# A change to a kernel

A Trainium2 kernel in Tile. Each change is traced through the code before it is run; then its result is given, and at the end why.

## The inputs

From the reference program:

~~~python
D_MODEL = 1024
BATCH = 1
SEQ = 512
DEPTH = 2
N_A = DEPTH // 2
N_B = DEPTH - N_A
EPS = 1e-6
D_FF = ((8 * D_MODEL + 3 * 256 - 1) // (3 * 256)) * 256
SSM_EXPAND = 2
D_INNER = SSM_EXPAND * D_MODEL
SSM_HEADDIM = 64
SSM_HEADS = D_INNER // SSM_HEADDIM
SSM_STATE = 128
SSM_GROUPS = 4
SSM_HPG = SSM_HEADS // SSM_GROUPS
CONV_W = 4
SSD_CHUNK = 256
D_XBC = D_INNER + 2 * SSM_GROUPS * SSM_STATE
D_SSM_IN = D_INNER + D_XBC + SSM_HEADS
NSA_HEADS = 16
NSA_KV_HEADS = 4
NSA_GROUP = NSA_HEADS // NSA_KV_HEADS
NSA_HEAD_DIM = 64
CMP_BLOCK = 32
CMP_STRIDE = 16
CMP_HIDDEN = 256
SEL_BLOCK = 64
N_SEL = 16
WINDOW = 512
Q_BLOCK = 128
N_BRANCH = 3
D_NSA_Q = NSA_HEADS * NSA_HEAD_DIM + NSA_HEADS * N_BRANCH
D_KV = 6 * NSA_KV_HEADS * NSA_HEAD_DIM
ROPE_THETA = 500000.0
ROT_DIMS = NSA_HEAD_DIM // 4
kernel_name = "yoco_mamba2_nsa_hybrid"
~~~

The reference program's inputs, by name, type and shape:

~~~text
x: float32 [1, 512, 1024]
c: float32 [1, 1024]
mod_w: float32 [2, 1024, 6144]
mod_b: float32 [2, 6144]
norm_pre_mix: float32 [2, 1024]
norm_post_mix: float32 [2, 1024]
norm_pre_ffn: float32 [2, 1024]
norm_post_ffn: float32 [2, 1024]
ffn_w_in: float32 [2, 1024, 5632]
ffn_w_out: float32 [2, 2816, 1024]
ssm_w_in: float32 [1, 1024, 5152]
ssm_conv_w: float32 [1, 4, 3072]
ssm_conv_b: float32 [1, 3072]
ssm_dt_bias: float32 [1, 32]
ssm_a_log: float32 [1, 32]
ssm_d: float32 [1, 32]
ssm_norm: float32 [1, 2048]
ssm_w_out: float32 [1, 2048, 1024]
kv_norm: float32 [1024]
kv_mod_w: float32 [1024, 2048]
kv_mod_b: float32 [2048]
w_kv: float32 [1024, 1536]
cmp_pos_k: float32 [32, 64]
cmp_w1_k: float32 [2048, 256]
cmp_w2_k: float32 [256, 64]
cmp_pos_v: float32 [32, 64]
cmp_w1_v: float32 [2048, 256]
cmp_w2_v: float32 [256, 64]
nsa_w_q: float32 [1, 1024, 1072]
nsa_w_o: float32 [1, 1024, 1024]
~~~

## The kernel

This version passes the check below. Parts that the changes do not touch are left out, as marked.

~~~python
from contextlib import ExitStack
import numpy as np
import concourse.bass as bass
import concourse.tile as tile
from concourse import mybir
from concourse._compat import with_exitstack
F32 = mybir.dt.float32
F32R = mybir.dt.float32r
BF16 = mybir.dt.bfloat16
I32 = mybir.dt.int32
AF = mybir.ActivationFunctionType
OP = mybir.AluOpType
AX = mybir.AxisListType
P = 128
S = 512
D = 1024
DFF = 2816
KD = D // P
KF = DFF // P
DI = 2048
KI = DI // P
EPS = 1e-6
NEG = -1.0e30
N_ACC = 2
MODS_SSM = (0, 0, 0, 4, 8)
MODS_IN = (*range(40, 48), *range(96, 112), 48, 49)
MODS_OUT = tuple(range(50, 83))
MODS_KV = tuple(range(83, 96))
PLAIN = 5
FULL = [slice(0, S)]
HALVES = [slice(0, S // 2), slice(S // 2, S)]
def run(steps):
    for _ in steps:
        pass
class Weights:
    def __init__(self, kern, dram, start=0):
        self.kern, self.dram = kern, dram
        self.unit, self.skip, self.left = start // 8, start % 8, 0
        self.queue = []
    def prefetch(self):
        self.queue.append(self.kern.split_unit(self.dram[self.unit]))
        self.unit += 1
    def next(self, count=1):
        if self.left == 0:
            if not self.queue:
                self.prefetch()
            self.hi, self.lo = self.queue.pop(0)
            self.left, self.skip = 8 - self.skip, 0
        i = 8 - self.left
        self.left -= count
        assert self.left >= 0
        return (self.hi[:, i * P:(i + count) * P], self.lo[:, i * P:(i + count) * P])
    def held(self):
        assert self.left == 0
        hi, lo = self.kern.split_unit(self.dram[self.unit], held=True)
        self.unit += 1
        return [(hi[:, i * P:(i + 1) * P], lo[:, i * P:(i + 1) * P]) for i in range(8)]
class Late:
    def __init__(self, kern):
        self.kern, self.flat, self.made = kern, [], {}
    def add(self, x):
        self.flat.append(x)
    def __len__(self):
        return len(self.flat)
    def __getitem__(self, k):
        if k not in self.made:
            m = self.kern.big(dt=F32R)
            self.kern.split(m[:, 0], m[:, 1], self.flat[k])
            self.made[k] = (m[:, 0], m[:, 1])
        return self.made[k]
class Kernel:
    def __init__(self, ctx, tc, a):
        self.tc, self.nc, self.a = tc, tc.nc, a
        pool = lambda name, bufs=1, **kw: ctx.enter_context(tc.tile_pool(name=name, bufs=bufs, **kw))
        self.const = pool("const")
        self.rawp = pool("rawp", 4)
        self.wp = pool("wp", 6)
        self.t2 = pool("t2", 8)
        self.b4 = pool("b4", 33)
        self.small = pool("small", 2)
        self.psum = pool("psum", 3, space=bass.MemoryType.PSUM)
        self.dram = pool("dram", 1, space=bass.MemoryType.DRAM)
    def acc(self):
        return self.psum.tile([P, 512], F32, name="acc", bufs=N_ACC)
    def seg(self):
        return self.psum.tile([P, 512], F32, name="seg", bufs=6 - N_ACC)
    def banks(self, n, i=0):
        if n == 2:
            return [self.acc(), self.acc()] if i == 0 else [self.seg(), self.seg()]
        return [self.acc() for _ in range(min(n, N_ACC))] + [self.seg() for _ in range(n - N_ACC)]
    def mi(self):
        return self.psum.tile([P, 512], F32, name="mi", bufs=2)
    def tmp(self, shape=(P, 512), dt=F32):
        return self.t2.tile(list(shape), dt, name="t2")
    def big(self, shape=(P, 2, 512), dt=F32):
        return self.b4.tile(list(shape), dt, name="b4")
    def split(self, hi, lo, src, bias=None):
        nc = self.nc
        if bias is None:
            nc.scalar.activation(hi, src, AF.Copy)
            nc.vector.tensor_tensor(out=lo, in0=src, in1=hi.bitcast(F32), op=OP.subtract)
        else:
            nc.scalar.activation(hi, src, AF.Identity, bias=bias)
            nc.vector.scalar_tensor_tensor(out=lo, in0=src, scalar=bias, in1=hi.bitcast(F32),
                                           op0=OP.add, op1=OP.subtract)
    def split_unit(self, dram, held=False):
        nc = self.nc
        raw = self.rawp.tile([P, 1024], F32, name="raw")
        nc.sync.dma_start(raw, dram)
        if held:
            hi, lo = self.big((P, 1024), F32R), self.big((P, 1024), F32R)
        else:
            hi, lo = (self.wp.tile([P, 1024], F32R, name="w") for _ in range(2))
        self.split(hi, lo, raw)
        return hi, lo
    def mm3(self, ps, wh, wl, xh, xl, start, stop, more=False):
        nc = self.nc
        nc.tensor.matmul(ps, wh, xh, start=start, stop=False, skip_group_check=more)
        nc.tensor.matmul(ps, wh, xl, start=False, stop=False, skip_group_check=more)
        nc.tensor.matmul(ps, wl, xh, start=False, stop=stop, skip_group_check=more)
    def linear(self, weights, x, ps=None):
        ps = self.acc() if ps is None else ps
        for k, (xh, xl) in enumerate(x):
            wh, wl = weights.next()
            self.mm3(ps, wh, wl, xh, xl, k == 0, k == len(x) - 1)
        return ps
    def product(self, ps, x, w, start):
        for k in range(4):
            ks = slice(k * P, (k + 1) * P)
            self.mm3(ps, w[:, 0, ks], w[:, 1, ks], x[k][0], x[k][1], start and k == 0, k == 3, more=True)
    def factors(self, h, x, ks):
        nc = self.nc
        part = lambda k0, sl: [(h[k][0][:, sl], h[k][1][:, sl]) for k in range(k0 + ks, k0 + ks + 2)]
        for name, k0, sl in (("a11", 0, HALVES[0]), ("a12", 4, HALVES[0]), ("a22", 4, HALVES[1])):
            x.setdefault(name, []).extend(part(k0, sl))
# ... lines 136 to 145 left out
        def done(name, s):
            t = self.big((P, 2, 2, 256), F32R)
            self.split(t[:, 0], t[:, 1], s)
            x.setdefault(name, []).extend((t[:, 0, k], t[:, 1, k]) for k in range(2))
# ... lines 150 to 154 left out
    def rights(self, dram, i):
        nc = self.nc
        xr, yr = (self.rawp.tile([P, 1024], F32, name="raw") for _ in range(2))
        t2, t3, t4 = (self.st.tile([P, 512], F32, name="st") for _ in range(3))
# ... lines 159 to 161 left out
        nc.gpsimd.dma_start(xr[:, 512:1024], dram[i][:, 0:512], accum_op=OP.add)
        nc.gpsimd.dma_start(t3, dram[i + 1][:, 512:1024], accum_op=OP.add)
        b11, t1, b21, b22 = xr[:, 0:512], xr[:, 512:1024], yr[:, 0:512], yr[:, 512:1024]
        nc.gpsimd.tensor_tensor(out=t2, in0=b22, in1=t1, op=OP.add)
        nc.gpsimd.tensor_tensor(out=t4, in0=b21, in1=t2, op=OP.add)
        out = {}
        for name, src in (("b11", b11), ("b21", b21), ("t2", t2), ("t3", t3), ("t1", t1), ("b22", b22), ("t4", t4)):
            out[name] = (lambda src=src: self.split_half(src))
        return out
    def seven(self, dram, units, x, done, first):
        nc = self.nc
        late = None
        for i in list(units) + [None]:
            if i is not None:
                w = first if i == units[0] else self.rights(dram, i)
                one, two = self.acc(), self.seg()
                pa, pb = self.tmp(), self.tmp((P, 256))
                b1, b2, b3 = one[:, 0:256], two[:, 0:256], two[:, 256:512]
                self.product(b1, x["a11"], w["b11"](), True)
                nc.scalar.activation(pa[:, 0:256], b1, AF.Copy)
                self.product(b3, x["a12"], w["b21"](), True)
                nc.vector.tensor_tensor(out=pa[:, 0:256], in0=pa[:, 0:256], in1=b3, op=OP.add)
            if late is not None:
                j, lw, l1, l2, la, lb = late
                self.product(l1, x["s4"], lw["b22"](), False)
                self.product(l2, x["a22"], lw["t4"](), False)
                nc.vector.tensor_tensor(out=la[:, 256:512], in0=la[:, 256:512], in1=l2, op=OP.add)
                done(j, la, lb, l1)
                late = None
            if i is not None:
                self.product(b1, x["s2"], w["t2"](), False)
                nc.scalar.activation(pa[:, 256:512], b1, AF.Copy)
                self.product(b2, x["s3"], w["t3"](), True)
                self.product(b1, x["s1"], w["t1"](), False)
                nc.scalar.activation(pb, b1, AF.Copy)
                nc.vector.tensor_tensor(out=pb, in0=pb, in1=b2, op=OP.add)
                late = (i, w, b1, b2, pa, pb)
    def split_half(self, src):
        w = self.wp.tile([P, 2, 512], F32R, name="w")
        self.split(w[:, 0], w[:, 1], src)
        return w
    def linear_start(self, weights, x, count, parts):
        pss = self.banks(count)
        ws = [weights.held() for _ in range(count)]
        for sl in parts:
            for ps, w in zip(pss, ws):
                for k, (xh, xl) in enumerate(x):
                    self.mm3(ps[:, sl], w[k][0], w[k][1], xh[:, sl], xl[:, sl], k == 0, k == len(x) - 1)
        return pss
    def mod(self, n):
        nc = self.nc
        raw = self.rawp.tile([P, 1024], F32, name="raw")
        nc.sync.dma_start(raw, self.a["mod"][n])
        nc.vector.scalar_tensor_tensor(out=raw, in0=raw, scalar=1.0, in1=self.cs, op0=OP.mult, op1=OP.mult,
                                       accum_out=self.modc[:, n:n + 1])
        nc.vector.tensor_tensor(out=self.modc[:, n:n + 1], in0=self.modc[:, n:n + 1],
                                in1=self.col("mod_b", n), op=OP.add)
    def mod_cols(self, first):
        return self.modc[:, first:first + KD]
    def col(self, name, i=0, n=1):
        o = VEC[name][0] + i
        return self.vec[:, o:o + n]
    def scale_cols(self, gain, mod0, plus):
        o = self.const.tile([P, KD], F32, name=f"sc_{gain[0]}_{gain[1]}")
        self.nc.vector.scalar_tensor_tensor(out=o, in0=self.mod_cols(mod0), scalar=float(plus),
                                            in1=self.col(gain[0], gain[1], KD), op0=OP.add, op1=OP.mult)
        return o
    def rsqrt(self, sums, n):
        nc = self.nc
        w = sums.shape[-1]
        v = self.small.tile([P, 4], F32, name="v")[:, 0:w]
        nc.vector.tensor_scalar(v, sums, -0.5 / n, -0.5 * EPS, op0=OP.mult, op1=OP.add)
        y0 = self.small.tile([P, 4], I32, name="y0")[:, 0:w]
        nc.vector.tensor_scalar(y0, v.bitcast(I32), -0.5, 519526879.0, op0=OP.mult, op1=OP.add)
        y = y0.bitcast(F32)
        t = self.small.tile([P, 4], F32, name="t")[:, 0:w]
        for i in range(3):
            if w > 2:
                nc.vector.tensor_tensor(out=t, in0=y, in1=y, op=OP.mult)
                nc.vector.tensor_tensor(out=t, in0=t, in1=v, op=OP.mult)
            for j in range(w if w <= 2 else 0):
                nc.vector.scalar_tensor_tensor(out=t[:, j:j + 1], in0=y[:, j:j + 1], scalar=y[:, j:j + 1],
                                               in1=v[:, j:j + 1], op0=OP.mult, op1=OP.mult)
            y2 = self.small.tile([P, 4], F32, name="y2")[:, 0:w]
            nc.vector.scalar_tensor_tensor(out=y2, in0=t, scalar=1.5, in1=y, op0=OP.add, op1=OP.mult)
            y = y2
        return y
    def rstd(self, sums, n):
        nc = self.nc
        ps = self.mi()
        for t in range(4):
            nc.tensor.matmul(ps[:, t:t + 1], sums[:, t * P:(t + 1) * P], self.ones[:, 0:1], start=True, stop=True)
        y = self.rsqrt(ps[:, 0:4], n)
        ps = self.mi()
        for t in range(4):
            nc.tensor.transpose(ps[:, t * P:(t + 1) * P], y[:, t:t + 1].to_broadcast([P, P]), self.ident)
        return ps
    def unit_rows(self, x, out):
        nc = self.nc
        n = len(x)
        s = self.small.tile([P, 4], F32, name="sx", bufs=4)[:, 0:n]
        for t in range(n):
            if t % 2 and n > 2:
                nc.vector.scalar_tensor_tensor(out=out[t], in0=x[t], scalar=1.0, in1=x[t], op0=OP.mult, op1=OP.mult,
                                               accum_out=s[:, t:t + 1])
            else:
                nc.scalar.activation(out[t], x[t], AF.Square, accum_out=s[:, t:t + 1])
        rs = self.rsqrt(s, D)
        for t in range(n):
            if t % 2:
                nc.scalar.activation(out[t], x[t], AF.Copy, scale=rs[:, t:t + 1])
            else:
                nc.vector.tensor_scalar(out[t], x[t], rs[:, t:t + 1], None, op0=OP.mult)
    def turned(self, xn, k, count=1):
        ps = self.mi()
        n = len(xn)
        for j in range(count):
            for t in range(n):
                at = (j * n + t) * P
                self.nc.tensor.transpose(ps[:, at:at + P], xn[t][:, (k + j) * P:(k + j + 1) * P], self.ident)
        return [ps[:, j * n * P:(j + 1) * n * P] for j in range(count)]
    def modulate(self, h, src, scale, shift, k, sl):
        nc = self.nc
        u = self.tmp((P, sl.stop - sl.start))
        if k % 2:
            nc.vector.tensor_scalar(u, src, scale[:, k:k + 1], shift[:, k:k + 1], op0=OP.mult, op1=OP.add)
        else:
            nc.scalar.activation(u, src, AF.Identity, scale=scale[:, k:k + 1], bias=shift[:, k:k + 1])
        self.split(h[k][0][:, sl], h[k][1][:, sl], u)
    def rows(self, cols):
        nc = self.nc
        o = self.big((P, D))
        for i in range(2):
            ps = self.mi()
            for j in range(4):
                nc.tensor.transpose(ps[:, j * P:(j + 1) * P], cols[:, 4 * i + j:4 * i + j + 1].to_broadcast([P, P]),
                                    self.ident)
            nc.scalar.activation(o[:, i * 512:(i + 1) * 512], ps, AF.Copy)
        return o
    def pairs(self, n):
        out = []
        for _ in range(n):
            t = self.big(dt=F32R)
            out.append((t[:, 0], t[:, 1]))
        return out
    def mm3_rows(self, ps, x, t, wh, wl, start, stop):
        nc = self.nc
        ts = slice(t * P, (t + 1) * P)
        nc.tensor.matmul(ps, x[0][:, ts], wh, start=start, stop=False)
        nc.tensor.matmul(ps, x[0][:, ts], wl, start=False, stop=False)
        nc.tensor.matmul(ps, x[1][:, ts], wh, start=False, stop=stop)
    def project_out(self, dram, x, x_src, gain, x_dst, first=None, after=None, mods=(), held=()):
        nc = self.nc
        nk = len(x)
        row = self.rows(gain)
        sq = self.small.tile([P, 2, 4], F32, name="sq")
        yg = [None] * 4
        def evacuate(ps, t, c):
            junk = self.tmp()
            nc.scalar.activation(junk, ps, AF.Square, accum_out=sq[:, c, t:t + 1])
            if yg[t] is None:
                yg[t] = self.big((P, D))
            cs = slice(512 * c, 512 * c + 512)
            nc.vector.tensor_tensor(out=yg[t][:, cs], in0=ps, in1=row[:, cs], op=OP.mult)
        cols = [0, 1]
        if first is not None:
            cols = [1]
            weights = Weights(self, dram)
            pss = first
            for k in range(nk):
                wh, wl = weights.next(4)
                for t in range(4):
                    self.mm3_rows(pss[t], x[k], t, wh, wl, k == 0, k == nk - 1)
                if k < len(mods):
                    self.mod(mods[k])
            mods = mods[nk:]
            for t in range(4):
                evacuate(pss[t], t, 0)
        xin = self.load_x(x_src)
        held = list(held)
        for i in range(2):
            if first is not None:
                weights = Weights(self, dram, 4 * nk)
            elif i == 0:
                held += [self.split_unit(dram[k], held=True) for k in range(len(held), nk)]
            ts = [2 * i, 2 * i + 1]
            pss = self.banks(2, i) if first is not None else self.banks(4, i)
            apart = nk if held else 6
            kept = []
            for k in range(nk):
                for ci, c in enumerate(cols):
                    if held:
                        wh, wl = (w[:, 512 * c:512 * c + 512] for w in held[k])
                    else:
                        wh, wl = weights.next(4)
                    if k >= nk - apart:
                        kept.append((k, ci, wh, wl))
                        continue
                    for t in ts:
                        self.mm3_rows(pss[2 * ci + t - ts[0]], x[k], t, wh, wl, k == 0, k == nk - 1)
                if mods and i and k % 2 == 0:
                    self.mod(mods[0])
                    mods = mods[1:]
            for t in ts:
                for k, ci, wh, wl in kept:
                    self.mm3_rows(pss[2 * ci + t - ts[0]], x[k], t, wh, wl, k == 0, k == nk - 1)
                for ci, c in enumerate(cols):
                    evacuate(pss[2 * ci + t - ts[0]], t, c)
            for part in ([t] for t in ts) if after is None else [ts]:
                lo, hi = part[0], part[-1] + 1
                s = self.small.tile([P, 2], F32, name="s")[:, 0:hi - lo]
                nc.vector.tensor_tensor(out=s, in0=sq[:, 0, lo:hi], in1=sq[:, 1, lo:hi], op=OP.add)
                rs = self.rsqrt(s, D)
                for t in part:
                    for cs in [slice(0, D)] if after is not None else [slice(0, 512), slice(512, D)]:
                        nc.vector.scalar_tensor_tensor(out=xin[t][:, cs], in0=yg[t][:, cs], scalar=rs[:, t - lo:t - lo + 1],
                                                       in1=xin[t][:, cs], op0=OP.mult, op1=OP.add)
                        nc.sync.dma_start(x_dst[t][:, cs], xin[t][:, cs])
            if after is not None:
                xn = [yg[t] for t in ts]
                self.unit_rows([xin[t] for t in ts], xn)
                after(xn, HALVES[i])
    def constants(self, places, name):
        t = self.big((P, sum(n for _, n in places.values())))
        self.nc.sync.dma_start(t, self.a[name])
        return lambda key: t[:, places[key][0]:places[key][0] + places[key][1]]
    def load_x(self, src):
        out = []
        for t in range(4):
            out.append(self.big((P, D)))
            self.nc.sync.dma_start(out[t], src[t])
        return out
    def x_scratch(self, name):
        return self.dram.tile([4, P, D], F32, name=name)
    def run(self, out):
        nc = self.nc
        a = self.a
        self.vec = self.const.tile([P, NVEC], F32, name="vec")
        self.modc = self.const.tile([P, 112], F32, name="modc")
        self.ident = self.const.tile([P, P], F32, name="ident")
        self.identb = self.const.tile([P, P], BF16, name="identb")
        self.ones = self.const.tile([P, P], F32, name="ones")
        crow = self.rawp.tile([P, D], F32, name="raw")[0:1]
        self.cs = self.big((P, D))
        nc.sync.dma_start(crow, a["c"])
        x = self.load_x(a["x"])
        nc.scalar.dma_start(self.ident, a["ident"])
        nc.scalar.dma_start(self.vec, a["vec"])
        nc.gpsimd.memset(self.ones, 1.0)
        nc.vector.tensor_copy(out=self.identb, in_=self.ident)
        for i in range(2):
            ps = self.mi()
            nc.tensor.matmul(ps, self.ones[0:1, :], crow[:, i * 512:(i + 1) * 512], start=True, stop=True)
            nc.scalar.activation(self.cs[:, i * 512:(i + 1) * 512], ps, AF.Silu)
        xa, xb, xc = (self.x_scratch(n) for n in ("xa", "xb", "xc"))
        h = self.mamba(x, a["x"], xa)
        h = self.ffn(0, h, xa, xb)
        h = self.nsa(h, xb, xc)
        self.ffn(1, h, xc, out)
    def before(self, gain, mod0, keep=None):
        h, scales = [], []
        def after(xn, sl):
            if not h:
                h.extend(self.pairs(KD))
                scales.append(self.scale_cols(gain, mod0 + 8, 1.0))
            scale = scales[0]
            for k in range(0, KD, 2):
                src = self.turned(xn, k, 2)
                for j in range(2):
                    self.modulate(h, src[j], scale, self.mod_cols(mod0), k + j, sl)
                    if keep is not None:
                        self.nc.scalar.activation(keep[k + j][:, sl], src[j], AF.Copy)
        return h, after
    def ffn(self, i, h, x_src, x_dst):
        nc = self.nc
        win = Weights(self, self.a[f"ffn_in{i}"])
        pss = self.linear_start(win, h, 6, HALVES)
        mid = Late(self)
        flat = []
        def tile(f):
            if f % 2 == 0:
                flat.append(self.big())
            return flat[f // 2][:, f % 2]
        def start(f, pa, pb):
            s = self.tmp()
            nc.scalar.activation(s, pa, AF.Silu)
            m = tile(f)
            nc.vector.tensor_tensor(out=m, in0=s, in1=pb, op=OP.mult)
            mid.add(m)
        es = ExitStack()
        self.st = es.enter_context(self.tc.tile_pool(name="seven", bufs=5))
        x, dram, units = {}, self.a[f"ffn_in{i}"], range(2 * PLAIN, 2 * KF, 2)
        mods = [] if i else list(MODS_IN)
        engines = mybir.EngineType
        with self.tc.manual_schedule(engines={engines.Activation, engines.DVE, engines.Pool}):
            a = self.factors(h, x, 0)
            next(a)
            win.prefetch()
            start(0, *pss[0:2])
            win.prefetch()
            b = self.factors(h, x, 2)
            next(b)
            start(1, *pss[2:4])
            win.prefetch()
            start(2, *pss[4:6])
            run(a)
            win.prefetch()
            run(b)
            pss = [self.linear(win, h) for _ in range(2)]
            first = self.rights(dram, units[0])
            start(3, *pss)
            pss = [self.linear(win, h) for _ in range(2)]
            for name in ("b11", "b21"):
                w = first[name]()
                first[name] = lambda w=w: w
            start(4, *pss)
        def done(unit, a, b, b1):
            nc.scalar.activation(a, a, AF.Silu)
            m = tile(unit // 2)
            for part, v in ((m[:, 0:256], b1), (m[:, 256:512], b)):
                at = a[:, 0:256] if v is b1 else a[:, 256:512]
                nc.vector.scalar_tensor_tensor(out=part, in0=at, scalar=-1.0, in1=v, op0=OP.mult, op1=OP.mult)
            mid.add(m)
            for _ in range(1 + unit // 2 % 2):
                if mods:
                    self.mod(mods.pop(0))
        with es:
            self.seven(dram, units, x, done, first)
        gain = self.scale_cols(("post_ffn", 8 * i), 48 * i + 40, 0.0)
        first = [self.seg() for _ in range(4)]
        if i:
            return self.project_out(self.a["ffn_out1"], mid, x_src, gain, x_dst, first)
        keep = [self.big() for _ in range(KD // 2)]
        keep = [keep[k // 2][:, k % 2] for k in range(KD)]
        h, after = self.before(("kv_norm", 0), 96, keep)
        self.project_out(self.a["ffn_out0"], mid, x_src, gain, x_dst, first, after, MODS_OUT)
        return h, keep
    def conv(self, ps, j):
        nc = self.nc
        t = self.tmp()
        nc.scalar.activation(t, ps, AF.Identity, scale=self.col("conv_w", 3 * 24 + j), bias=self.col("conv_b", j))
        for i in (1, 2, 3):
            nc.vector.scalar_tensor_tensor(out=t[:, i:S], in0=ps[:, 0:S - i], scalar=self.col("conv_w", (3 - i) * 24 + j),
                                           in1=t[:, i:S], op0=OP.mult, op1=OP.add)
        return t
    def steps(self, ps, c):
        nc = self.nc
        t = self.tmp((32, 512))
        nc.scalar.activation(t, ps[0:32, :], AF.Identity, bias=self.col("dt_bias")[0:32])
        yield
        pt = self.mi()
        for b in range(4):
            nc.tensor.transpose(pt[:, b * 32:(b + 1) * 32], t[:, b * P:(b + 1) * P], self.ident[0:32, 0:32])
        x, m, e, d, s, z, p = (lambda b: [b[:, i] for i in range(7)])(self.big((P, 7, P)))
        nc.vector.tensor_copy(out=x, in_=pt[:, 0:128])
        nc.vector.tensor_scalar(m, x, 0.0, None, op0=OP.max)
        nc.vector.scalar_tensor_tensor(out=e, in0=x, scalar=-1.0, in1=x, op0=OP.mult, op1=OP.min)
        yield
        nc.scalar.activation(e, e, AF.Exp)
        nc.vector.tensor_scalar(d, e, 2.0, None, op0=OP.add)
        nc.vector.reciprocal(d, d)
        nc.vector.tensor_tensor(out=s, in0=e, in1=d, op=OP.mult)
        nc.vector.tensor_tensor(out=z, in0=s, in1=s, op=OP.mult)
        nc.vector.tensor_scalar(p, z, 1.0 / 17.0, None, op0=OP.mult)
        for q in (15.0, 13.0, 11.0, 9.0, 7.0, 5.0, 3.0):
            nc.vector.scalar_tensor_tensor(out=p, in0=p, scalar=1.0 / q, in1=z, op0=OP.add, op1=OP.mult)
        nc.vector.scalar_tensor_tensor(out=p, in0=p, scalar=1.0, in1=s, op0=OP.add, op1=OP.mult)
        dt = self.keep.tile([P, 4, 32], F32, name="dt")
        nc.vector.scalar_tensor_tensor(out=dt.rearrange("p b h -> p (b h)"), in0=p, scalar=2.0, in1=m,
                                       op0=OP.mult, op1=OP.add)
        al = self.keep.tile([P, 32], F32, name="al")
        src = self.a["a_log"]
        nc.sync.dma_start(al, bass.AP(tensor=src.tensor, offset=src.offset, ap=[[0, P], [1, 32]]))
        nc.scalar.activation(al, al, AF.Exp)
        da = self.tmp((P, 4, 32))
        for b in range(4):
            nc.vector.scalar_tensor_tensor(out=da[:, b], in0=dt[:, b], scalar=-1.0, in1=al, op0=OP.mult, op1=OP.mult)
        ps = self.mi()
        tri = c("tri")
        v = ps[:, 0:128].rearrange("p (b h) -> p b h", h=32)
        last = ps[:, 128:160]
        yield
        self.tc.keep_in_program_order(nc.tensor.matmul(v[:, 0:4:2], tri, da[:, 0:4:2], start=True, stop=True))
        nc.tensor.matmul(v[:, 1:4:2], tri, da[:, 1:4:2], start=True, stop=False)
        nc.tensor.matmul(v[:, 1:4:2], self.ones, da[:, 0:4:2], start=False, stop=True)
# ... lines 547 to 550 left out
        self.nacs = self.keep.tile([P, 4, 32], F32, name="nacs")
        nc.vector.tensor_scalar(self.nacs, acs, -1.0, None, op0=OP.mult)
        self.tdt = self.keep.tile([P, 2, 32], F32, name="tdt")
# ... lines 554 to 562 left out
        self.acsd = self.dram.tile([32, S], F32, name="acsd")
        nc.sync.dma_start(self.acsd, at)
        self.dt = dt
    def mamba(self, x, x_src, x_dst):
        nc = self.nc
        with ExitStack() as es:
            self.keep = es.enter_context(self.tc.tile_pool(name="ssm", bufs=1))
# ... lines 570 to 574 left out
            scale = self.const.tile([P, KD], F32, name="sc_first")
            pss = self.banks(6)
            for k in range(KD):
                self.mod(k)
                self.mod(8 + k)
                nc.vector.scalar_tensor_tensor(out=scale[:, k:k + 1], in0=self.modc[:, 8 + k:9 + k], scalar=1.0,
                                               in1=self.col("pre_mix", k), op0=OP.add, op1=OP.mult)
# ... lines 582 to 586 left out
            def split_group(g):
                for u in yn[g]:
                    m = self.big(dt=F32R)
                    self.split(m[:, 0], m[:, 1], u)
                    xo.append((m[:, 0], m[:, 1]))
            mods = range(16, 24)
            for g in range(4):
                tiles = [16 + g, 20 + g] + [4 * g + j for j in range(4)]
# ... lines 595 to 618 left out
                else:
                    for i in range(6):
                        nc.scalar.activation(u[i], self.conv(self.linear(w, h), tiles[i]), AF.Silu)
                for j in mods[MODS_SSM[g]:MODS_SSM[g + 1]]:
                    self.mod(j)
                yn.append(self.ssd(g, u[0], u[1], u[2:], w, h, c, zs))
                if g:
                    split_group(g - 1)
            split_group(3)
            gain = self.scale_cols(("post_mix", 0), 16, 0.0)
            h, after = self.before(("pre_ffn", 0), 24)
            self.project_out(self.a["ssm_out"], xo, x_src, gain, x_dst, self.banks(4), after, range(24, 40))
        return h
    def gate(self, w, h, out, ps=None):
        ps = self.linear(w, h, ps)
        self.nc.scalar.activation(out, ps, AF.Silu)
        return out
    def exponents(self, hd, c):
        nc = self.nc
        e = self.big((P, 768))
        nc.sync.dma_start(e[:, 0:512], self.acsd[hd:hd + 1, :].to_broadcast([P, 512]))
        v = e[:, 0:512].rearrange("p (k b l) -> p k b l", k=2, b=2)
        mask = c("mask_t")[:, None, :].to_broadcast([P, 2, P])
        nc.gpsimd.tensor_tensor(out=e[:, 512:768].rearrange("p (k l) -> p k l", k=2), in0=v[:, :, 1], in1=mask,
                                op=OP.add)
        nc.gpsimd.tensor_tensor(out=v[:, :, 0], in0=v[:, :, 0], in1=mask, op=OP.add)
        return e
    def ssd(self, g, bt, ct, xs, w, h, c, zs):
# ... lines 647 to 686 left out
        ssq = self.small.tile([P, 512], F32, name="ssq")
# ... lines 688 to 729 left out
    def rope(self, ps, factor, flat, out):
        nc = self.nc
        nc.scalar.activation(flat, ps, AF.Copy, scale=factor)
        yield
        sw = self.tmp()
        nc.vector.stream_shuffle(out=sw, in_=flat, mask=ROT_SWAP)
        nc.gpsimd.tensor_tensor(out=sw, in0=sw, in1=self.sin, op=OP.mult)
        r = self.tmp()
        nc.vector.tensor_tensor(out=r, in0=flat, in1=self.cos, op=OP.mult)
        yield
        nc.vector.tensor_tensor(out=r, in0=r, in1=sw, op=OP.add)
        hl = self.big(dt=F32R)
        nc.scalar.activation(hl[:, 0], r, AF.Copy)
        yield
        nc.vector.tensor_tensor(out=hl[:, 1], in0=r, in1=hl[:, 0].bitcast(F32), op=OP.subtract)
        out(hl)
    def compress_in(self, ps, t, t2):
        nc = self.nc
        d = self.tmp((P, 2, 256))
        nc.scalar.activation(d, ps.rearrange("p (i two) -> p two i", two=2), AF.Copy)
        for i in range(2):
            for par in range(2):
                nc.sync.dma_start(t2[64 * par:64 * par + 64, 2 * t + i], d[64 * i:64 * i + 64, par])
    def compress_blocks(self, t2, which):
        nc = self.nc
        pe = self.col("pe_" + which, 0, 16)
        win = t2.rearrange("p h (c r) -> p r h c", r=8)
        out = []
        for g in range(2):
            hi = self.big((P, 8, 4, 32), F32R)
            lo = self.big((P, 8, 4, 32), F32R)
            nc.gpsimd.memset(hi[:, :, 1:4, 31:32].bitcast(F32), 0.0)
            nc.gpsimd.memset(lo[:, :, 1:4, 31:32].bitcast(F32), 0.0)
            self.split(hi[:, :, :, 0:31], lo[:, :, :, 0:31], win[:, :, :, g:g + 31])
            self.split(hi[:, :, 0, 31], lo[:, :, 0, 31], pe[:, 8 * g:8 * g + 8])
            out += [(hi[:, r].rearrange("p h c -> p (h c)"), lo[:, r].rearrange("p h c -> p (h c)")) for r in range(8)]
        return out
    def compress(self, blocks, which, c):
        nc = self.nc
        weights = Weights(self, self.a["cmp1_" + which])
        ps = self.mi()
        for r, (hi, lo) in enumerate(blocks):
            wh, wl = weights.next(2)
            self.mm3(ps[:, 0:256], hi, lo, wh, wl, r == 0, r == 15)
        hid = self.tmp((P, 256))
        nc.vector.tensor_copy(out=hid, in_=ps[:, 0:256])
        ps = self.mi()
        for b in range(2):
            nc.tensor.matmul(ps[:, b * P:(b + 1) * P], hid[:, b * P:(b + 1) * P], c("add_pe"), start=True, stop=True)
        ht = self.tmp((P, 2, P))
        nc.scalar.activation(ht.rearrange("p a b -> p (a b)"), ps[:, 0:256], AF.Silu)
        return ht
    def nsa(self, came, x_src, x_dst):
        nc = self.nc
        hk, xt = came
        with ExitStack() as es:
            keep = self.keep = es.enter_context(self.tc.tile_pool(name="att", bufs=1))
            c = self.constants(CST_A, "cst_a")
            self.mask_q = keep.tile([P, P], BF16, name="mask_q")
            nc.vector.tensor_copy(out=self.mask_q, in_=c("mask_q"))
            rot = self.big()
            self.cos, self.sin = rot[:, 0], rot[:, 1]
            nc.sync.dma_start(self.cos, self.a["cos"])
            nc.sync.dma_start(self.sin, self.a["sin"])
            w2 = keep.tile([P, 2, 192], F32, name="w2")
            nc.sync.dma_start(w2, self.a["cmp2"])
            kc = keep.tile([P, 4, 64], F32, name="kc")
            nc.gpsimd.memset(kc, 0.0)
            mods = list(MODS_KV)
            w = Weights(self, self.a["kv"])
            pss = self.linear_start(w, hk, 6, HALVES)
            tile = lambda: pss.pop(0) if pss else self.linear(w, hk)
            t2 = {}
            for which in "kv":
                t2[which] = self.big((P, 4, 256))
                for t in range(2):
                    self.compress_in(tile(), t, t2[which])
            ks = [[self.big(dt=F32R) for _ in range(2)] for _ in range(4)]
            for br in range(2):
                for t in range(2):
                    def spread(hl, br=br, t=t):
                        for i in range(2):
                            for part in range(2):
                                for half in range(2):
                                    nc.sync.dma_start(ks[2 * t + i][part][64 * half:64 * half + 64, br].bitcast(F32),
                                                      hl[64 * i:64 * i + 64, part].bitcast(F32))
                    run(self.rope(tile(), 1.0, self.tmp(), spread))
                    self.mod(mods.pop(0))
            blocks = {which: self.compress_blocks(t2[which], which) for which in "kv"}
            pv = self.banks(4)
            for k in range(KD):
                wh, wl = w.next(4)
                for b in range(4):
                    bs = slice(b * P, (b + 1) * P)
                    self.mm3(pv[b], hk[k][0][:, bs], hk[k][1][:, bs], wh, wl, k == 0, k == KD - 1)
                for _ in range(1 if k else 2):
                    self.mod(mods.pop(0))
            vt = []
            for b in range(4):
                if b % 2 == 0:
                    v2 = self.big()
                nc.scalar.activation(v2[:, b % 2], pv[b], AF.Copy)
                vt.append(v2[:, b % 2])
            scale = self.scale_cols(("pre_mix", 8), 48 + 8, 1.0)
            h = self.pairs(KD)
            for k in range(KD):
                self.modulate(h, xt[k], scale, self.mod_cols(48), k, FULL[0])
            w = Weights(self, self.a["q"])
            ps = self.linear(w, h)
            gt = self.tmp((64, 512))
            nc.scalar.activation(gt, ps[0:64], AF.Copy)
            ps = self.mi()
            for b in range(4):
                nc.tensor.transpose(ps[:, b * 64:(b + 1) * 64], gt[:, b * P:(b + 1) * P], self.ident[0:64, 0:64])
            gates = keep.tile([P, 4, 64], F32, name="gates")
            nc.vector.tensor_scalar(gates.rearrange("p a b -> p (a b)"), ps[:, 0:256], -80.0, None, op0=OP.max)
            nc.scalar.activation(gates, gates, AF.Exp, scale=-1.0)
            nc.vector.tensor_scalar(gates, gates, 1.0, None, op0=OP.add)
            nc.vector.reciprocal(gates, gates)
            flats = {}
            def queries(t):
                if t % 2 == 0:
                    flats[t // 2] = self.big()
                ps = self.acc()
                for k, (xh, xl) in enumerate(h):
                    wh, wl = w.next()
                    self.mm3(ps, wh, wl, xh, xl, k == 0, k == KD - 1)
                    yield
                yield from self.rope(ps, 0.125, flats[t // 2][:, t % 2], lambda hl: qs.update({t: hl}))
            qs = {}
            run(queries(0))
            ht = {}
            for which in "kv":
                ht[which] = self.compress(blocks[which], which, c)
            w.prefetch()
            ps = self.mi()
            for b in range(2):
                nc.tensor.matmul(ps[:, 0:P], w2[:, b, 0:P], ht["k"][:, b], start=b == 0, stop=b == 1)
            v = ps[:, 0:P].rearrange("p (h c) -> p h c", c=32)
            for i in range(2):
                nc.vector.tensor_copy(out=kc[64 * i:64 * i + 64, :, 32 * i:32 * i + 32], in_=v[64 * i:64 * i + 64])
            vc = self.big((P, 4, 2, P))
            nc.gpsimd.memset(vc, 0.0)
            rep = self.big((P, 2, 4, 4, 32))
            for b in range(2):
                nc.vector.tensor_copy(out=rep[:, b], in_=ht["v"][:, b].rearrange("p (h c) -> p h c", c=32)[:, :, None, :]
# ... lines 876 to 889 left out
            def av(t, b):
                if b == order[0]:
                    pos[t] = self.acc()
                self.weigh(pos[t], p.pop((t, b)), vt, t, b, b == order[0])
                if b == order[-1]:
                    nc.tensor.matmul(pos[t], vc[:, t // 2, t % 2], pcs[t // 2], start=False, stop=True,
                                     skip_group_check=True)
                    m = self.big(dt=F32R)
                    self.split(m[:, 0], m[:, 1], pos.pop(t))
                    o.append((m[:, 0], m[:, 1]))
            with self.tc.manual_schedule(engines={mybir.EngineType.PE, mybir.EngineType.Activation}):
# ... lines 901 to 906 left out
                for n, (t, b) in enumerate(units):
# ... lines 908 to 912 left out
                    nxt = units[n + 1] if n + 1 < len(units) else None
                    if nxt is not None:
                        p[nxt] = self.scores(qs[nxt[0]], ks[nxt[0] // 2], nxt[0], nxt[1])
                    if b == order[0]:
# ... lines 917 to 922 left out
                    for _ in range(fills[b]):
                        next(fill, None)
                    if nxt is not None:
                        self.normalise(p[nxt], gates, *nxt)
                    if t + 3 < 8 and b == order[1]:
                        w.prefetch()
                    if (t, b) in ((6, 2), (7, 3), (7, 1)):
# ... lines 930 to 934 left out
                av(*units[-1])
            gain = self.scale_cols(("post_mix", 8), 48 + 16, 0.0)
            h, after = self.before(("pre_ffn", 8), 48 + 24)
            self.project_out(self.a["o"], o, x_src, gain, x_dst, after=after, held=held)
        return h
    def compressed(self, flat, kc, gates, kv, c, o):
# ... lines 941 to 953 left out
        m = self.small.tile([P, 16], F32, name="cm")
# ... lines 955 to 960 left out
        d = self.small.tile([P, 4, 4], F32, name="cd")
# ... lines 962 to 972 left out
    def scores(self, q, ks, t, b):
# ... lines 974 to 977 left out
        nm = self.small.tile([P, 4], F32, name="nm", bufs=4)
        d = self.small.tile([P, 4], F32, name="d", bufs=4)
# ... lines 980 to 1008 left out
    def normalise(self, unit, gates, t, b):
        nc = self.nc
        d = unit["d"]
        nc.vector.reciprocal(d, d)
        g = gates[:, b, 6 * t:6 * t + 6].rearrange("p (i r) -> p i r", r=3)[:, :, 1:3]
        nc.vector.tensor_tensor(out=d.rearrange("p (i r) -> p i r", r=2), in0=d.rearrange("p (i r) -> p i r", r=2),
                                in1=g, op=OP.mult)
        for i, p in enumerate(unit["p"]):
            nc.vector.tensor_scalar(p, p, d[:, i:i + 1], None, op0=OP.mult)
    def turn_over(self, unit, b, part):
# ... lines 1019 to 1025 left out
        out = []
        if b and part == 0 or b == 0 and part == 0:
            unit["wt"] = [self.big((P, 4, n))] if b < 2 else [self.big((P, 2, n)) for _ in range(2)]
        wt = unit["wt"]
# ... lines 1030 to 1042 left out
        return out
    def weigh(self, po, unit, vt, t, b, first):
        bs = slice(b * P, (b + 1) * P)
        kv = t // 2
        for r in range(2):
            for a in range(b + 1):
                for i in range(2):
                    self.nc.tensor.matmul(po[64 * i:64 * i + 64, bs],
                                          vt[a][:, r * 256 + kv * 64:r * 256 + kv * 64 + 64],
                                          unit["w"][2 * i + r][:, a * P:(a + 1) * P],
                                          start=first and r == 0 and a == 0, stop=True,
                                          skip_group_check=True)
@with_exitstack
def trunk(ctx, tc, a, out):
    Kernel(ctx, tc, a).run(out)
ROT_SWAP = list(range(8, 16)) + list(range(0, 8)) + list(range(16, 32))
def _places(items):
    at, o = {}, 0
    for name, n in items:
        at[name] = (o, n)
        o += n
    return at, o
VEC, NVEC = _places([("mod_b", 112), ("pre_mix", 16), ("post_mix", 16), ("pre_ffn", 16), ("post_ffn", 16),
                     ("kv_norm", 8), ("conv_w", 96), ("conv_b", 24), ("ssm_norm", 16), ("ssm_d", 16),
                     ("dt_bias", 1), ("pe_k", 16), ("pe_v", 16)])
CST_M, _ = _places([("tri", 128), ("mask_t", 128)])
CST_A, _ = _places([("mask_q", 128), ("add_pe", 128), ("cmp_add", 128), ("cmp_ok", 128)])
# ... lines 1070 to 1084 left out
    return np.eye(P, dtype=np.float32), m, q, np.concatenate([cos, cos]), np.concatenate([sin, sin])
def _cols(v):
    return np.ascontiguousarray(v).reshape(-1, P).T
def _blocks(w, order):
    k, n = w.shape
    b = w.reshape(k // P, P, n // P, P).transpose(0, 2, 1, 3)
    i = np.array(order)
    b = b[i[:, 0], i[:, 1]]
    return np.ascontiguousarray(b.reshape(-1, 8, P, P).transpose(0, 2, 1, 3)).reshape(-1, P, 8 * P)
def _plain(w, tiles=None):
    k, n = w.shape[0] // P, w.shape[1] // P
    return _blocks(w, [(i, j) for j in (range(n) if tiles is None else tiles) for i in range(k)])
def _halves(w):
    return _blocks(w, [(k, n) for c in range(2) for k in range(w.shape[0] // P) for n in range(4 * c, 4 * c + 4)])
def _rows(w, width):
    k, n = w.shape
    per = 1024 // n
    return np.ascontiguousarray(w.reshape(k // P // per, per, P, n).transpose(0, 2, 1, 3)).reshape(-1, P, 1024)
def prepare(i):
    g = {k: np.asarray(v) for k, v in i.items()}
    r = {"c": g["c"], "a_log": g["ssm_a_log"].reshape(1, 32)}
    r["x"] = g["x"][0].reshape(4, P, D)
    r["mod"] = np.concatenate([g["mod_w"][0].T, g["mod_w"][1].T, g["kv_mod_w"].T]).reshape(112, P, D)
    vec = [_cols(g["mod_b"].reshape(-1)), _cols(g["kv_mod_b"])]
    for n in ("norm_pre_mix", "norm_post_mix", "norm_pre_ffn", "norm_post_ffn", "kv_norm"):
        vec.append(_cols(g[n].reshape(-1)))
    vec += [_cols(g["ssm_conv_w"][0].reshape(-1)), _cols(g["ssm_conv_b"][0]), _cols(g["ssm_norm"][0])]
    vec += [_cols(np.repeat(g["ssm_d"][0], 64)), np.tile(g["ssm_dt_bias"][0], 4)[:, None]]
# ... lines 1113 to 1118 left out
    w = np.concatenate([np.tile(dt, (1, 4)), z, xbc], 1)
# ... lines 1120 to 1144 left out
def kernel(**inputs):
    import concourse.bacc as bacc
    from concourse.bass_utils import run_bass_kernel_spmd
    arrays = {f"in_{k}_dram": v for k, v in prepare(inputs).items()}
    nc = bacc.Bacc("TRN2", target_bir_lowering=False, num_devices=1)
    a = {k[3:-5]: nc.dram_tensor(k, v.shape, F32, kind="ExternalInput").ap() for k, v in arrays.items()}
    out = nc.dram_tensor("out_0_dram", (4, P, D), F32, kind="ExternalOutput").ap()
    with tile.TileContext(nc) as tc:
        trunk(tc, a, out)
    r = run_bass_kernel_spmd(nc, [arrays], core_ids=[0])
    return np.asarray(r.results[0]["out_0_dram"]).reshape(1, S, D)
~~~

## The check

Each version is built for the chip and then run in the instruction-level simulator with its race detector on. The run must end, and the outputs must be finite and agree with the reference within bounds. A version can fail by a data race, a semaphore race, a deadlock, NaN or inf, wrong values, a read of memory that it has not written, or a refusal by the build. The simulator fills memory that was never written with NaN and refuses most reads of bytes that still belong to an earlier tile. Tile gives a tile its slot at its first write; tiles of one tag take their slots in the order in which the code first writes them, while other ready work may be reordered; a deadlock over slots is found when the kernel is built. The race detector takes semaphore waits and drains, with what follows from them, as order. Queue order serves between TensorE's matmuls and transposes, except in the row-tile case below; on another engine it does not order a compute instruction's write after an earlier compute instruction's read, whatever the distance. It also counts as data races, when nothing orders them, two engines on one PSUM bank and 32-partition quadrant, reads included; two matmuls from different row tiles of one tiling mode into one bank and quadrant; and two Pool instructions in which different Q7 cores both read or both write the same 16 partitions, the cores being counted from each operand's start partition. A wait on an engine's compute instruction covers its earlier compute instructions. Most reads of SBUF or PSUM bytes last written under another tensor's name are refused, padding included.

## Change 1, to the kernel above

~~~diff
--- before.py
+++ after.py
@@ -24,8 +24,7 @@
 N_ACC = 2
 MODS_SSM = (0, 0, 0, 4, 8)
 MODS_IN = (*range(40, 48), *range(96, 112), 48, 49)
-MODS_OUT = tuple(range(50, 83))
-MODS_KV = tuple(range(83, 96))
+MODS_OUT = (tuple(range(50, 88)), tuple(range(88, 96)))
 PLAIN = 5
 FULL = [slice(0, S)]
 HALVES = [slice(0, S // 2), slice(S // 2, S)]
@@ -208,9 +207,9 @@
                 for k, (xh, xl) in enumerate(x):
                     self.mm3(ps[:, sl], w[k][0], w[k][1], xh[:, sl], xl[:, sl], k == 0, k == len(x) - 1)
         return pss
-    def mod(self, n):
-        nc = self.nc
-        raw = self.rawp.tile([P, 1024], F32, name="raw")
+    def mod(self, n, raw=None):
+        nc = self.nc
+        raw = self.rawp.tile([P, 1024], F32, name="raw") if raw is None else raw
         nc.sync.dma_start(raw, self.a["mod"][n])
         nc.vector.scalar_tensor_tensor(out=raw, in0=raw, scalar=1.0, in1=self.cs, op0=OP.mult, op1=OP.mult,
                                        accum_out=self.modc[:, n:n + 1])
@@ -359,7 +358,7 @@
                         continue
                     for t in ts:
                         self.mm3_rows(pss[2 * ci + t - ts[0]], x[k], t, wh, wl, k == 0, k == nk - 1)
-                if mods and i and k % 2 == 0:
+                if mods and k % 2 == 0:
                     self.mod(mods[0])
                     mods = mods[1:]
             for t in ts:
@@ -484,17 +483,17 @@
             mid.add(m)
             for _ in range(1 + unit // 2 % 2):
                 if mods:
-                    self.mod(mods.pop(0))
+                    self.mod(mods.pop(0), self.big((P, 1024)))
         with es:
             self.seven(dram, units, x, done, first)
         gain = self.scale_cols(("post_ffn", 8 * i), 48 * i + 40, 0.0)
         first = [self.seg() for _ in range(4)]
         if i:
-            return self.project_out(self.a["ffn_out1"], mid, x_src, gain, x_dst, first)
+            return self.project_out(self.a["ffn_out1"], mid, x_src, gain, x_dst, first, mods=MODS_OUT[1])
         keep = [self.big() for _ in range(KD // 2)]
         keep = [keep[k // 2][:, k % 2] for k in range(KD)]
         h, after = self.before(("kv_norm", 0), 96, keep)
-        self.project_out(self.a["ffn_out0"], mid, x_src, gain, x_dst, first, after, MODS_OUT)
+        self.project_out(self.a["ffn_out0"], mid, x_src, gain, x_dst, first, after, MODS_OUT[0])
         return h, keep
     def conv(self, ps, j):
         nc = self.nc
@@ -795,7 +794,6 @@
             nc.sync.dma_start(w2, self.a["cmp2"])
             kc = keep.tile([P, 4, 64], F32, name="kc")
             nc.gpsimd.memset(kc, 0.0)
-            mods = list(MODS_KV)
             w = Weights(self, self.a["kv"])
             pss = self.linear_start(w, hk, 6, HALVES)
             tile = lambda: pss.pop(0) if pss else self.linear(w, hk)
@@ -814,7 +812,6 @@
                                     nc.sync.dma_start(ks[2 * t + i][part][64 * half:64 * half + 64, br].bitcast(F32),
                                                       hl[64 * i:64 * i + 64, part].bitcast(F32))
                     run(self.rope(tile(), 1.0, self.tmp(), spread))
-                    self.mod(mods.pop(0))
             blocks = {which: self.compress_blocks(t2[which], which) for which in "kv"}
             pv = self.banks(4)
             for k in range(KD):
@@ -822,8 +819,6 @@
                 for b in range(4):
                     bs = slice(b * P, (b + 1) * P)
                     self.mm3(pv[b], hk[k][0][:, bs], hk[k][1][:, bs], wh, wl, k == 0, k == KD - 1)
-                for _ in range(1 if k else 2):
-                    self.mod(mods.pop(0))
             vt = []
             for b in range(4):
                 if b % 2 == 0:
~~~

### Trace

1. The diff, hunk by hunk.
 - Constants: `MODS_OUT` becomes two tuples, 50..87 (38 indices) and 88..95 (8 indices). `MODS_KV` is gone.
 - `mod`: takes an optional `raw`, otherwise the "raw" tag of `rawp`.
 - `project_out`: `if mods and k % 2 == 0` now also fires at i = 0. Touches `rawp`, `modc` and `cs`.
 - `ffn`, `done`: the raw tile becomes `self.big((P, 1024))`, tag "b4", 33 slots.
 - `ffn`, end: `MODS_OUT[1]` goes to the project_out of i = 1, and `MODS_OUT[0]` to that of i = 0.
 - `nsa`: the list and its two groups of `self.mod(mods.pop(0))` are removed.

2. Which columns must exist, and where they are read. `mod(n)` is the only printed writer of `modc[:, n:n+1]`. The readers are `scale_cols` and `mod_cols`.
 - Layer 0 feed-forward: gain at 40..47. Kv norm: shift 96..103, scale 104..111.
 - nsa: `48 + 8` gives 56..63, `mod_cols(48)` gives 48..55, `48 + 16` gives 64..71. `before(("pre_ffn", 8), 48 + 24)` gives 72..79 and 80..87.
 - Layer 1 feed-forward: `48 * i + 40` with i = 1 gives 88..95.

3. Does `done` still write all of MODS_IN? The list has 8 + 16 + 2 = 26 entries. `done` runs for unit // 2 = 5..21, 17 calls. Nine are odd and take 2, eight are even and take 1: 18 + 8 = 26. Columns 40..49 and 96..111 are therefore written before the gain of layer 0, which follows `self.seven(...)`. `before` reads 96..111 later still.

4. Is the new raw operand legal? `big((P, 1024))` is F32, 4096 bytes per partition. The tag's default `(P, 2, 512)` F32 is also 4096 bytes, so the slot does not grow. The DMA fills all 1024 columns, then the Vector instruction reads it and `cs` from SBUF, both starting at partition 0. The Trainium skill's VectorE page asks two SBUF inputs of one instruction to start in one quadrant, and they do.

5. Can these new b4 tiles starve the tag in `seven`? In layer 0 the live tiles are `cs` 1, `h` 8, the split sums 8 (four names, two `factors` calls, one tile each), and `flat` up to 11: 28 of 33. Each mod tile needs only its DMA and one Vector instruction before release. Five slots remain for them, and none waits on a later b4 tile. The temporaries of `factors` are partly left out, so the count for their window is not closed. They come before the first `done` by the printed `run(a)` and `run(b)`.

6. Does project_out consume all 38 entries in layer 0? nk = 22. The first loop takes `mods[k]` for k = 0..21, columns 50..71. `mods = mods[nk:]` leaves 16. At i = 0, even k = 0, 2, .., 20 gives 11: columns 72..82. The `continue` for k >= 16 belongs to the inner `for ci` loop, so it does not skip the mod line. At i = 1, k = 0 to 8 takes 5: columns 83..87. All 38 are written, and nsa's reads of 48..87 are covered.

7. Other callers of project_out: mamba passes `range(24, 40)` with `first` not given. Previously its 16 entries could be taken only at i = 1, where nk = 16 gives only 8 even k. Is `first` really missing there? The call is `project_out(ssm_out, xo, x_src, gain, x_dst, self.banks(4), after, range(24, 40))`, so `self.banks(4)` is `first`. The first loop uses k = 0..15 for all 16, and nothing is left for the new i = 0 slot. Columns 24..39 stand as before.
 The nsa call has no mods.

8. The removed nsa calls. They wrote 83..95: four in the rope loop, then 2 + 7 = 9, total 13. Of these, 83..87 now come from step 6. Columns 88..95 have no writer in nsa any more.

9. Who writes 88..95 before their first read? In `ffn` with i = 1, `mods = [] if i else list(MODS_IN)`, so `done` writes none. After `self.seven(...)` the code runs `gain = self.scale_cols(("post_ffn", 8 * i), 48 * i + 40, 0.0)`. This emits a Vector instruction with `in0=self.mod_cols(88)`, i.e. `modc[:, 88:96]`. Only afterwards comes `return self.project_out(..., first, mods=MODS_OUT[1])`, whose first loop at k = 0..7 calls `self.mod(88)` .. `self.mod(95)`.
 The read stands first in program order. Tile tracks dependences by that order, so the later writes become writes after a read and are held behind it. No schedule can bring them forward.

10. Could anything else have filled those bytes? `modc` is one `const` tile of [P, 112], taken once in `run`. No memset of it is printed, and every printed write is one column by `mod`. The ranges of mamba are 0..15, `range(16, 24)` and 24..39, then MODS_IN and 50..87. Lines are left out in mamba, but the printed ranges already account for all its columns, and the diff removes the only earlier writer of 88..95. The read takes 8 columns by 128 partitions that were never written, and the simulator holds NaN there. The gain then goes through `self.rows(gain)` into `yg` and the output, so the value is used.

11. Slots, the one fault that could come earlier, at build. `cs` is a b4 tile whose last reader moves from nsa to the last project_out, so it holds one slot of 33 throughout attention.
 - Last project_out: 22 split tiles, `row` 1, `yg` 4, `xin` 4, `cs` 1: 32 of 33, with the flats gone by then. This fits.
 - Attention: `scores`, `turn_over`, `compressed` and the loop body are partly left out, and PE and Activation run under `manual_schedule`. The total cannot be formed, so a build deadlock there stays possible without being shown.

12. PSUM and ordering. `mod` touches no PSUM, and the removed calls carried no explicit waits, since Tile makes the semaphores. The extra mods at i = 0 cycle through the four "raw" slots together with the weights; each is released by its own Vector instruction. No race arises there.

13. Weighing. The uninitialised read of `modc[:, 88:96]` by `scale_cols` in the second feed-forward is certain on every schedule. It is met first as a read of unwritten memory. A slot deadlock in attention through the longer life of `cs` would be met earlier but is only possible. The forecast is a failure by reading memory that was never written.

Verdict before the run: it reads memory that it has not written, or goes out of bounds (chance of passing: 3 in 100).

### Result

The version read memory that it had not written, or went out of bounds.

~~~text
RuntimeError: Attempt to read data for sbuf tensor modc_79 (id: 7) accessed memory that's uninitialized
~~~

## Trying a fix

Step 9 found this fault: `modc_79` is the `modc` tile, and the second feed-forward's gain reads columns 88..95 before `project_out` calls `mod`. Its `done` must write them, as layer 0's does for 40..47; moving `gain` would not help, since `project_out` opens with `self.rows(gain)`.

~~~diff
--- before.py
+++ after.py
@@ -451,5 +451,5 @@
         self.st = es.enter_context(self.tc.tile_pool(name="seven", bufs=5))
         x, dram, units = {}, self.a[f"ffn_in{i}"], range(2 * PLAIN, 2 * KF, 2)
-        mods = [] if i else list(MODS_IN)
+        mods = list(MODS_OUT[1]) if i else list(MODS_IN)
         engines = mybir.EngineType
         with self.tc.manual_schedule(engines={engines.Activation, engines.DVE, engines.Pool}):
@@ -490,5 +490,5 @@
         first = [self.seg() for _ in range(4)]
         if i:
-            return self.project_out(self.a["ffn_out1"], mid, x_src, gain, x_dst, first, mods=MODS_OUT[1])
+            return self.project_out(self.a["ffn_out1"], mid, x_src, gain, x_dst, first)
         keep = [self.big() for _ in range(KD // 2)]
         keep = [keep[k // 2][:, k % 2] for k in range(KD)]
~~~

The eight entries are taken at units 5 to 9 (2, 1, 2, 1, 2), all before the gain. The new risk is b4 space in the second `seven`: 28 of 33 slots by step 5's count, as in layer 0, which takes 26 such tiles. The failed run got past the build with `cs` held through attention, so a slot deadlock there is unlikely. A race or wrong value hidden behind the first fault remains possible. Chance of passing: 90 in 100.

The patched version passed the check.

The pass confirms the cure: `done` writes 88 to 95 before the gain reads them (not run on a chip). The change's loads in the last `project_out` are given up. "must write them" is too strong: `row` is first used in `evacuate`, after the first loop, so moving `gain` and `self.rows(gain)` together past k = 7, still ahead of `evacuate`, is by the code another place. The two edits were tested only together.

## Why change 1 failed

The deciding rule is that a Vector instruction's read of a tile needs an earlier write of those bytes in program order. It comes from the code and the check's text. The message names `modc` but no column and no reader; the code gives columns 88..95, and the patch passed by giving them an earlier write. Before the change, `nsa` wrote these columns ahead of the second `ffn`. A chip would be harmed (not run): by the code, the gain would come from whatever bytes lay in `modc`, and the modulation sums would arrive too late.

The trace in hindsight. The forecast was right. Step 9 decided it.

Step 2 is false in "The readers are `scale_cols` and `mod_cols`": `mamba` also reads `self.modc[:, 8 + k:9 + k]` directly, and `mod` reads its own column.
Step 7 opens falsely with "with `first` not given"; the call passes `self.banks(4)`, as that step then says. Its next sentence, that the 16 entries could be taken only at i = 1, is false with it: the first loop took all 16 before the change as well.

Steps 5 and 11 lean on left-out parts of `factors` and of attention. The simulator reached the read, so the build found no slot deadlock, which settles both doubts for the failing version. The patched version still holds `cs` through attention, until the second `seven`, and built too. Step 10's lack of a memset rested partly on left-out lines of `mamba`; the message, together with the pass once 88..95 had an earlier write, settles it.

To carry over. When a change moves the writes of part of a shared tile to a later place, check that every read of that part still follows a write of it, including reads made for arguments before a callee is entered.
